# A change to a kernel

A Trainium2 kernel in Tile for eight cores. Each change is traced through the code before it is run; then its result is given, and at the end why.

## The inputs

From the reference program:

~~~python
D_MODEL = 1024
BATCH = 1
SEQ = 256
DEPTH = 1
GRID_W = 64
CTX_LEN = 256
RET_HEADS = 4
RET_QK_DIM = 256
RET_V_DIM = 512
RET_QK_W = RET_HEADS * RET_QK_DIM
RET_V_W = RET_HEADS * RET_V_DIM
RET_CHUNK = 128
CONV_W = D_MODEL
CONV_K = 3
N_BRANCH = 2
N_GROUPS = 4
EXPERTS_PER_GROUP = 8
N_EXPERTS = N_GROUPS * EXPERTS_PER_GROUP
EXPERT_HIDDEN = 512
TOP_K_IN_GROUP = 2
ROPE_BASE = 10000.0
NORM_EPS = 1e-6
GN_EPS = 1e-5
OFF_Q = 0
OFF_K = OFF_Q + RET_QK_W
OFF_V = OFF_K + RET_QK_W
OFF_G = OFF_V + RET_V_W
OFF_CB = OFF_G + RET_V_W
OFF_CC = OFF_CB + CONV_W
OFF_CH = OFF_CC + CONV_W
OFF_GATE = OFF_CH + CONV_W
PROJ_W = OFF_GATE + N_BRANCH * D_MODEL
kernel_name = "hybrid_retention_shortconv_hmoe_dit"
_drawn_inputs = setup_float32
def setup_float32(seed: int = 0) -> dict:
    key = jax.random.key(0)
    ks = jax.random.split(key, 24)
    nrm = jax.random.normal
    f32 = jnp.float32
    base_decay = -(5.0 + jnp.arange(RET_HEADS, dtype=f32)) * np.float32(np.log(2.0))
    return {
        'x': nrm(ks[0], (BATCH, SEQ, D_MODEL), f32),
        'c': nrm(ks[1], (BATCH, D_MODEL), f32),
        'ctx': nrm(ks[2], (BATCH, CTX_LEN, D_MODEL), f32),
        'c_ctx': nrm(ks[3], (D_MODEL,), f32),
        'w_mod': nrm(ks[4], (DEPTH, D_MODEL, 6 * D_MODEL), f32) * (0.5 * D_MODEL ** -0.5),
        'b_mod': nrm(ks[5], (DEPTH, 6 * D_MODEL), f32) * 0.02,
        'norm1_w': 1.0 + 0.02 * nrm(ks[6], (DEPTH, D_MODEL), f32),
        'norm2_w': 1.0 + 0.02 * nrm(ks[7], (DEPTH, D_MODEL), f32),
        'w_in': nrm(ks[8], (DEPTH, D_MODEL, PROJ_W), f32) * D_MODEL ** -0.5,
        'ret_log_decay': base_decay[None, None, :] + 0.1 * nrm(ks[9], (DEPTH, 2, RET_HEADS), f32),
        'ret_gn_w': 1.0 + 0.02 * nrm(ks[10], (DEPTH, RET_V_W), f32),
        'w_ret_o': nrm(ks[11], (DEPTH, RET_V_W, D_MODEL), f32) * RET_V_W ** -0.5,
        'conv_w': nrm(ks[12], (DEPTH, CONV_K, CONV_W), f32) * CONV_K ** -0.5,
        'w_conv_o': nrm(ks[13], (DEPTH, CONV_W, D_MODEL), f32) * CONV_W ** -0.5,
        'w_out': nrm(ks[14], (DEPTH, D_MODEL, D_MODEL), f32) * D_MODEL ** -0.5,
        'router_group_w': nrm(ks[15], (DEPTH, D_MODEL, N_GROUPS), f32) * D_MODEL ** -0.5,
        'router_group_b': 0.01 * nrm(ks[16], (DEPTH, N_GROUPS), f32),
        'router_expert_w': nrm(ks[17], (DEPTH, D_MODEL, N_EXPERTS), f32) * D_MODEL ** -0.5,
        'router_expert_b': 0.01 * nrm(ks[18], (DEPTH, N_EXPERTS), f32),
        'expert_w13': nrm(ks[19], (DEPTH, N_EXPERTS, D_MODEL, 2 * EXPERT_HIDDEN), f32) * D_MODEL ** -0.5,
        'expert_w2': nrm(ks[20], (DEPTH, N_EXPERTS, EXPERT_HIDDEN, D_MODEL), f32) * EXPERT_HIDDEN ** -0.5,
        'final_norm_w': 1.0 + 0.02 * nrm(ks[21], (D_MODEL,), f32),
    }
def setup_float32(seed=0):
    import zlib
    import numpy as np
    out = dict(_drawn_inputs(seed))
    spreads = {}
    factors = {'norm1_w': 5.032,
     'norm2_w': 18.278,
     'ret_gn_w': 64.0,
     'router_group_b': 64.0,
     'router_expert_b': 64.0,
     'final_norm_w': 7.457}
    for name, (base, spread) in spreads.items():
        noise = np.random.default_rng([zlib.crc32(name.encode()), seed]).standard_normal(out[name].shape)
        drawn = base * np.exp(spread * noise) if base else spread * noise
        out[name] = jnp.asarray(drawn.astype(out[name].dtype))
    for name, factor in factors.items():
        out[name] = (out[name] * factor).astype(out[name].dtype)
    return out
def setup_inputs():
    return {k: jnp.asarray(v).astype(jnp.bfloat16) for k, v in setup_float32(0).items()}
~~~

## The kernel

This version passes the check below. Parts that the changes do not touch are left out, as marked.

~~~python
# ... lines 1 to 4 stand in the diff
F32 = mybir.dt.float32
F16 = mybir.dt.float16
BF = mybir.dt.bfloat16
ALU = mybir.AluOpType
# ... lines 9 to 14 stand in the diff
        "c_ctx": (ALL,),
        "w_mod": (None, ALL, None),
        "ret_gn_w": (None, ALL),
        "w_ret_o": (None, ALL, None),
        "conv_w": (None, None, ALL),
        "w_conv_o": (None, None, ALL),
        "w_out": (None, None, ALL),
        "router_group_w": (None, ALL, None),
        "router_expert_w": (None, ALL, None),
        "expert_w13": (None, ALL, None, None),
        "expert_w2": (None, ALL, None, None),
        "final_norm_w": (ALL,),
    }
def rope_tables():
    inv = (10000.0 ** (-np.arange(64, dtype=np.float32) / np.float32(64))).astype(np.float32)
    p = np.arange(128) % 64
    sign = np.where(np.arange(128) < 64, -1.0, 1.0).astype(np.float32)[:, None]
    row = (np.arange(4, dtype=np.float32)[None, :] * inv[p][:, None]).astype(np.float32)
    col = (np.arange(64, dtype=np.float32)[None, :] * inv[p][:, None]).astype(np.float32)
    return np.concatenate([np.cos(row), np.sin(row) * sign, np.cos(col), np.sin(col) * sign], axis=1).astype(np.float32)
def kernel(tc, ins, outs):
    nc = tc.nc
# ... lines 37 to 50 stand in the diff
            return pp.tile([128, 1024], dt, name=name, tag="ps")
# ... lines 52 to 57 stand in the diff
        rB = T("rB", [128, 8, 256], F16)
        rC = T("rC", [128, 8, 256], F16)
# ... lines 60 to 106 stand in the diff
        sp.dma_start(out=wr[:, 0:4], in_=ins["router_group_w"][0])
        sp.dma_start(out=wr[:, 4:36], in_=ins["router_expert_w"][0])
# ... lines 109 to 125 stand in the diff
        g.affine_select(idf[:], ones[:, 0:128], pattern=[[1, 128]], compare_op=ALU.is_equal, fill=0.0, base=0, channel_multiplier=-1)
        idh = T("idh", [128, 128], F16)
        g.tensor_copy(idh[:], idf[:])
        idb = T("idb", [128, 128], BF)
        g.tensor_copy(idb[:], idf[:])
        Fd = T("Fd", [128, 256], F32)
        g.iota(Fd[:], pattern=[[1, 256]], base=0, channel_multiplier=-1, allow_small_or_imprecise_dtypes=True)
        upper = T("upper", [128, 128], BF)
        v.tensor_scalar(upper[:], Fd[:, 0:128], 0.0, None, ALU.is_gt)
        onesb = T("onesb", [128, 128], BF)
        g.memset(onesb[:], 1.0)
        io1 = T("io1", [128, 32], F32)
        g.iota(io1[:], pattern=[[1, 32]], base=1, channel_multiplier=0, allow_small_or_imprecise_dtypes=True)
        nhalf = T("nhalf", [128, 4], F32)
        v.memset(nhalf[:], -0.5)
# ... lines 141 to 147 stand in the diff
                cc.wait_inc(cc.sems[i], inc, acquire=[dst[:]])
            th = T("th", [128, 2], F32)
            s.activation(th[:], cT[:], ACTF.Tanh, scale=0.5)
            sc2 = T("sc2", [128, 2], F32)
            v.scalar_tensor_tensor(sc2[:], th[:], 1.0, cT[:], ALU.add, ALU.mult)
            sc = T("sc", [128, 2], F16)
            v.tensor_scalar(sc[:], sc2[:], 0.5, None, ALU.mult)
            psA = PS("psA")
            for jk in range(16):
                pe.matmul(psA[:, 2 * jk : 2 * jk + 2], lhsT=wmod[:, jk * 128 : (jk + 1) * 128], rhs=sc[:], start=True, stop=True)
            payA = T("payA", [128, 32], F32)
            v.tensor_copy(payA[:], psA[:, 0:32])
            exchange(0, rA, payA, "R p f -> S p R f")
            psR = PSH(BF, "psR")
            pe.transpose(psR[:, 0:69], rows[0:69, :], idb[0:69, 0:69])
            cols = T("cols", [128, 72], F32)
            v.tensor_copy(cols[:, 0:69], psR[:, 0:69])
# ... lines 165 to 200 stand in the diff
                v.tensor_scalar(t1[:, kt], t1[:, kt], lg[:, 0:1], None, ALU.mult)
                v.tensor_scalar(t2[:, kt], Fd[:], off, 0.0, ALU.add, ALU.min)
                v.scalar_tensor_tensor(t1[:, kt], t2[:, kt], nlb[:], t1[:, kt], ALU.mult, ALU.add)
                s.activation(Dm[:, kt], t1[:, kt], ACTF.Exp)
                v.tensor_scalar(t1[:, 2 + kt], Fd[:], 256.0 + off, lg[:, 0:1], ALU.add, ALU.mult)
                v.tensor_scalar(t2[:, 2 + kt], Fd[:], -256.0 + off, nlb[:], ALU.add, ALU.mult)
                s.activation(t1[:, 2 + kt], t1[:, 2 + kt], ACTF.Exp)
                s.activation(t2[:, 2 + kt], t2[:, 2 + kt], ACTF.Exp)
                g.tensor_add(Dm[:, 2 + kt], t1[:, 2 + kt], t2[:, 2 + kt])
# ... lines 210 to 231 stand in the diff
                (rope[:, 0:4].unsqueeze(2).broadcast_to([128, 4, 64]), rope[:, 4:8].unsqueeze(2).broadcast_to([128, 4, 64])),
# ... lines 233 to 240 stand in the diff
                r4 = lambda ap: ap.rearrange("p (a b) -> p a b", a=4)
# ... lines 242 to 263 stand in the diff
                ps = PS("pss")
                for m in range(2):
                    pe.matmul(ps[:, 0:256], lhsT=kT[:, m, kt * 128 : (kt + 1) * 128], rhs=qT[:, m], start=(m == 0), stop=(m == 1))
                v.scalar_tensor_tensor(P[:, kt], ps[:, 0:256], 1.0 / 16, Dm[:, kt], ALU.mult, ALU.mult)
            st6 = T("st6", [128, 2, 6], F32)
            mv = T("mv", [128, 2, 2], F32)
            payS = T("payS", [128, 2, 2], F32)
            psy = []
            for t in range(2):
                ps = PS("psy")
                for kt in range(4):
                    pe.matmul(ps[:, 0:256], lhsT=P[:, kt, t * 128 : (t + 1) * 128], rhs=vt[:, kt], start=(kt == 0), stop=(kt == 3))
                psy.append(ps)
                v.bn_stats(st6[:, t], ps[:, 0:256])
                v.bn_aggr(mv[:, t], st6[:, t])
            v.tensor_copy(payS[:, :, 0:1], mv[:, :, 0:1])
            v.scalar_tensor_tensor(payS[:, :, 1:2], mv[:, :, 0:1], 1.0, mv[:, :, 0:1], ALU.mult, ALU.mult)
            v.tensor_tensor(payS[:, :, 1:2], payS[:, :, 1:2], mv[:, :, 1:2], ALU.add)
# ... lines 282 to 302 stand in the diff
            v.tensor_tensor(tp[:, :, 1:65], psc[1][:, 0:256].rearrange("p (a b) -> p a b", a=4), cch[:].rearrange("p (a b) -> p a b", a=4), ALU.mult)
            u = EB("u", [128, 4, 64], F32)
            v.tensor_scalar(u[:], tp[:, :, 1:65], cw[:, 1:2], None, ALU.mult)
            v.scalar_tensor_tensor(u[:], tp[:, :, 0:64], cw[:, 0:1], u[:], ALU.mult, ALU.add)
            v.scalar_tensor_tensor(u[:], tp[:, :, 2:66], cw[:, 2:3], u[:], ALU.mult, ALU.add)
            payU = T("payU", [128, 256], F16)
            v.tensor_tensor(payU[:], psc[2][:, 0:256], u[:].rearrange("p a b -> p (a b)"), ALU.mult)
            exchange(2, rU, payU, "R p f -> S p R f")
            gt = T("gt", [128, 2, 256], F32)
# ... lines 312 to 354 stand in the diff
            payA2 = T("payA2", [128, 50], F32)
            v.tensor_copy(payA2[:, 0:32], psA2[:, 0:32])
            v.tensor_copy(payA2[:, 32:50].bitcast(BF), wr[:])
            exchange(4, rA2, payA2, "R p f -> S p R f")
            mB = T("mB", [128, 4, 8], F32)
            v.tensor_reduce(mB[:].rearrange("p j k -> p (j k)"), rA2[:, :, 0:32].rearrange("p r f -> p f r"), AX.X, ALU.add)
            v.tensor_tensor(mB[:], mB[:], bm[:, 2:6], ALU.add)
            a2 = T("a2", [128, 8], F32)
            v.scalar_tensor_tensor(a2[:], mB[:, 2], 1.0, n2, ALU.add, ALU.mult)
            loc = T("loc", [128, 4, 1], F32)
            v.tensor_copy(loc[:], mB[:, :, bass.ds(r_v, 1)])
            a2l = T("a2l", [128, 1], F32)
            v.tensor_copy(a2l[:], a2[:, bass.ds(r_v, 1)])
            RI = T("RI", [128, 164], F32)
            v.tensor_scalar(RI[:, 0:36], wr[:], a2l[:], 32.0, ALU.mult, ALU.mult)
            v.tensor_copy(RI[:, 36:164], idf[:])
            wrf = T("wrf", [128, 8, 36], F32)
            v.tensor_copy(wrf[:], rA2[:, :, 32:50].bitcast(BF))
            psc0 = PS("psconst")
            for k in range(8):
                pe.matmul(psc0[:, 0:36], lhsT=mB[:, 1, k : k + 1].broadcast_to([128, 128]), rhs=wrf[:, k], start=(k == 0), stop=(k == 7))
            lconst = T("lconst", [128, 36], F32)
            v.tensor_tensor(lconst[:], psc0[:, 0:36], rb[:], ALU.add)
            psg2 = PS("psg2")
            pe.matmul(psg2[:, 0:128], lhsT=loc[:, 3].broadcast_to([128, 128]), rhs=idf[:], start=True, stop=True)
            g2r = T("g2r", [128, 128], F32)
            v.tensor_copy(g2r[:], psg2[:, 0:128])
            psxT = PSH(BF, "psxT")
            for t in range(2):
# ... lines 384 to 406 stand in the diff
            mg1 = T("mg1", [128, 256], F32)
            v.tensor_tensor(mg1[:], psco[:, 0:256], gt[:, 1], ALU.mult)
            psr = PS("psr")
            for t in range(2):
                for R in range(8):
                    pe.matmul(psr[:, t * 128 : (t + 1) * 128], lhsT=rB[:, R, t * 128 : (t + 1) * 128], rhs=idh[:], start=(R == 0), stop=(R == 7))
            mg0 = T("mg0", [128, 256], F32)
            v.tensor_tensor(mg0[:], psr[:, 0:256], gt[:, 0], ALU.mult)
            payC = T("payC", [128, 256], F16)
            v.tensor_tensor(payC[:], mg0[:], mg1[:], ALU.add)
            exchange(5, rC, payC, "R p f -> S p R f")
            psm = PS("psm")
            for R in range(8):
                pe.matmul(psm[:, 0:256], lhsT=wou[:, R], rhs=rC[:, R], start=(R == 0), stop=(R == 7))
            x1T = T("x1T", [128, 256], F32)
            v.scalar_tensor_tensor(x1T[:], psm[:, 0:256], loc[:, 0], xlT[:], ALU.mult, ALU.add)
            payD = T("payD", [128, 202], F32)
            lgp = payD[:, 128:202].rearrange("p (t f) -> p t f", t=2)
            x1o = T("x1o", [128, 2, 128], F32)
            junk = T("junk", [128, 2, 128], F32)
            for t in range(2):
                ps = PS("psl")
                pe.matmul(ps[:, 0:164], lhsT=x1T[:, t * 128 : (t + 1) * 128], rhs=RI[:], start=True, stop=True)
                s.activation(junk[:, t], ps[:, 36:164], ACTF.Square, accum_out=lgp[:, t, 36:37])
                v.tensor_copy(lgp[:, t, 0:36], ps[:, 0:36])
                v.tensor_copy(payD[:, t * 64 : (t + 1) * 64].bitcast(F16), ps[:, 36:164])
                v.tensor_copy(x1o[:, t], ps[:, 36:164])
            exchange(6, rD, payD, "R p f -> S p R f")
            L = T("L", [128, 2, 37], F32)
            v.tensor_reduce(L[:].rearrange("p t f -> p (t f)"), rD[:, :, 128:202].rearrange("p r f -> p f r"), AX.X, ALU.add)
            r2 = T("r2", [128, 2, 1], F32)
            rsqrt(r2[:].rearrange("p a b -> p (a b)"), L[:, :, 36], 1024e-6, 2)
            lo = T("lo", [128, 2, 36], F32)
            for t in range(2):
                v.scalar_tensor_tensor(lo[:, t], L[:, t, 0:36], r2[:, t], lconst[:], ALU.mult, ALU.add)
            gm = T("gm", [128, 2, 1], F32)
            v.tensor_reduce(gm[:], lo[:, :, 0:4], AX.X, ALU.max)
            gmb = gm[:].broadcast_to([128, 2, 4])
# ... lines 445 to 448 left out
            v.tensor_tensor(Em[:], lo[:, :, 4:36].rearrange("p t (g e) -> p t g e", g=4), pen[:].unsqueeze(3).broadcast_to([128, 2, 4, 8]), ALU.add)
# ... lines 450 to 453 left out
            v.tensor_tensor(gd[:], lo[:, :, 0:4], gmb, ALU.subtract)
            s.activation(gd[:], gd[:], ACTF.Exp)
            gs = T("gs", [128, 2, 1], F32)
            v.tensor_reduce(gs[:], gd[:], AX.X, ALU.add)
            Emy = T("Emy", [128, 2, 4], F32)
            v.tensor_copy(Emy[:], Em[:].rearrange("p t g e -> p t (g e)")[:, :, bass.ds(r_v * 4, 4)])
            sel = T("sel", [128, 2, 4], BF)
            v.tensor_tensor(sel[:], Emy[:], m8[:, :, 1:2].broadcast_to([128, 2, 4]), ALU.is_ge)
            psk_ = PS("psrank")
# ... lines 463 to 467 left out
            v.tensor_tensor(ex[:, :, 0:4], Emy[:], m1b.broadcast_to([128, 2, 4]), ALU.subtract)
            v.tensor_tensor(ex[:, :, 4:5], m8[:, :, 1:2], m1b, ALU.subtract)
            v.tensor_scalar(ex[:], ex[:], 0.0, None, ALU.min)
            s.activation(ex[:], ex[:], ACTF.Exp)
            den = T("den", [128, 2, 1], F32)
            v.tensor_scalar(den[:], ex[:, :, 4:5], 1.0, None, ALU.add)
# ... lines 474 to 476 left out
            v.tensor_tensor(cb[:], ex[:, :, 0:4], den[:].broadcast_to([128, 2, 4]), ALU.mult)
            sid = T("sid", [128, 2, 4], F32)
            v.scalar_tensor_tensor(sid[:].rearrange("p t e -> p (t e)"), psk_[:, 0:8], 1.0, sel[:].rearrange("p t e -> p (t e)"), ALU.add, ALU.mult)
            Sl = LB("Sl", [128, 2, 4, 32], F16)
            v.tensor_tensor(Sl[:], io1[:].unsqueeze(1).unsqueeze(1).broadcast_to([128, 2, 4, 32]), sid[:].unsqueeze(3).broadcast_to([128, 2, 4, 32]), ALU.is_equal)
            Sr = LB("Sr", [128, 2, 128], F16)
            Sc = LB("Sc", [128, 2, 4, 32], F16)
            for t in range(2):
                v.tensor_scalar(Sr[:, t], Sl[:, t].rearrange("p e c -> p (e c)"), r2[:, t], 32.0, ALU.mult, ALU.mult)
            g.tensor_tensor(Sc[:], Sl[:], cb[:].unsqueeze(3).broadcast_to([128, 2, 4, 32]), ALU.mult)
            h2 = LB("h2", [128, 8, 128], BF)
            for kh in range(2):
                ps = PS("psgat")
                for kk in range(4):
                    R = kh * 4 + kk
                    for t in range(2):
                        pe.matmul(ps[:, kk * 128 : (kk + 1) * 128], lhsT=rD[:, R, t * 64 : (t + 1) * 64].bitcast(F16), rhs=Sr[:, t], start=(t == 0), stop=(t == 1))
                for kk in range(4):
                    R = kh * 4 + kk
                    if kk % 2:
                        s.activation(h2[:, R], ps[:, kk * 128 : (kk + 1) * 128], ACTF.Identity, bias=mB[:, 1, R : R + 1], scale=a2[:, R : R + 1])
                    else:
                        v.tensor_scalar(h2[:, R], ps[:, kk * 128 : (kk + 1) * 128], a2[:, R : R + 1], mB[:, 1, R : R + 1], ALU.mult, ALU.add)
            psS = PSH(F16, "psS")
            for t in range(2):
                pe.transpose(psS[:, t * 128 : (t + 1) * 128], Sc[:, t].rearrange("p e c -> p (e c)"), idh[:])
            ScT = LB("ScT", [128, 256], F16)
            s.copy(ScT[:], psS[:, 0:256])
            hid = [PS("hid0"), PS("hid1")]
            for k in range(8):
                for n in range(2):
                    for e in range(4):
# ... lines 509 to 518 stand in the diff
            psa = PSH(BF, "psa")
            for k in range(4):
# ... lines 521 to 527 stand in the diff
                for k in range(4):
                    for e in range(4):
# ... lines 530 to 536 stand in the diff
                for t in range(2):
                    ps = PS("pssc")
                    pe.matmul(ps[:], lhsT=ScT[:, t * 128 : (t + 1) * 128], rhs=Y[:, n * 512 : (n + 1) * 512], start=True, stop=True)
                    (v.tensor_copy if t else s.copy)(payE[:, 4 * n : 4 * n + 4, t, :], ps[:].rearrange("p (a b) -> p a b", a=4))
            inc = cc.remote_dma_broadcast_einops(rE[:], payE[:].rearrange("p s t d -> p s (t d)"), remote_sem=cc.sems[7], rearrange="R p S f -> S p R f")
            cc.wait_inc(cc.sems[7], inc, acquire=[rE[:]])
            psf = PS("psf")
            for R in range(8):
                pe.matmul(psf[:, 0:256], lhsT=idb[:], rhs=rE[:, R], start=(R == 0), stop=(R == 7))
            g.tensor_scalar(fnw[:], fnw[:], 32.0, None, ALU.mult)
            x2 = LB("x2", [128, 2, 128], F32)
            payF = LB("payF", [128, 130], F32)
            fsq = payF[:, 128:130]
            for t in range(2):
                v.tensor_tensor(x2[:, t], psf[:, t * 128 : (t + 1) * 128], g2r[:], ALU.mult)
                v.tensor_tensor(x2[:, t], x2[:, t], x1o[:, t], ALU.add)
                s.activation(junk[:, t], x2[:, t], ACTF.Square, accum_out=fsq[:, t : t + 1])
                v.tensor_tensor(payF[:, t * 64 : (t + 1) * 64].bitcast(BF), x2[:, t], fnw[:], ALU.mult)
            exchange(8, rF, payF, "R p f -> S p R f")
# ... lines 556 to 562 stand in the diff
            else:
                v.tensor_scalar(ot[:, t], rF[:, :, t * 64 : (t + 1) * 64].bitcast(BF), fs[:, t : t + 1], None, ALU.mult)
            sp.dma_start(out=out[0, t * 128 : (t + 1) * 128, :], in_=ot[:, t].rearrange("p r d -> p (r d)"))
~~~

## The check

Each version is built for the chip and then run in the instruction-level simulator with its race detector on. The run must end, and the outputs must be finite and agree with the reference within bounds. A version can fail by a data race, a semaphore race, a deadlock, NaN or inf, wrong values, a read of memory that it has not written, or a refusal by the build. The simulator fills memory that was never written with NaN and refuses most reads of bytes that still belong to an earlier tile. Tile gives a tile its slot at its first write; tiles of one tag take their slots in the order in which the code first writes them, while other ready work may be reordered; a deadlock over slots is found when the kernel is built.

## Change 1, to the kernel above

~~~diff
--- before.py
+++ after.py
@@ -1,4 +1,3 @@
-from contextlib import ExitStack
 import numpy as np
 import concourse.bass as bass
 from concourse import mybir
@@ -9,6 +8,7 @@
 ACTF = mybir.ActivationFunctionType
 AX = mybir.AxisListType
 ALL = ("core_a", "core_b", "hbm")
+DEPTH = 3
 def input_shard_spec():
     return {
         "c": (None, ALL),
@@ -37,14 +37,21 @@
     out = outs[0]
     v, s, g, pe, sp = nc.vector, nc.scalar, nc.gpsimd, nc.tensor, nc.sync
     GROUPS = [list(range(8))]
-    early = ExitStack()
-    late = ExitStack()
-    with tc.sbuf_pool(name="sb", bufs=1) as sb, tc.psum_pool(name="psp", bufs=8) as pp, late:
-        eb = early.enter_context(tc.sbuf_pool(name="eb", bufs=1))
-        def EB(name, shape, dt):
-            return eb.tile(shape, dt, name=name)
+    with tc.sbuf_pool(name="sb", bufs=1) as sb, tc.sbuf_pool(name="mx", bufs=1) as mx, tc.psum_pool(name="psp", bufs=8) as pp:
         def T(name, shape, dt):
             return sb.tile(shape, dt, name=name)
+        EB = LB = T
+        def MX(name, shape, dt, kb):
+            return mx.tile(shape, dt, name=name, offset=kb * 1024)
+        chain = []
+        def wload(dst, src):
+            ins_ = sp.dma_start(out=dst, in_=src)
+            if len(chain) >= DEPTH:
+                tc.add_manual_dep(
+                    ins_.ins, chain[-DEPTH].ins.name,
+                    mybir.DependencyInfo(mybir.DependencyClass.Sync, mybir.DependencyReason.DATA), reason="keep the queues short",
+                )
+            chain.append(ins_)
         def PS(name="ps"):
             return pp.tile([128, 512], F32, name=name, tag="ps")
         def PSH(dt, name="psh"):
@@ -52,6 +59,8 @@
         r_sp = sp.partition_id()
         r_v = v.partition_id()
         rA = T("rA", [128, 8, 32], F32)
+        rX = T("rX", [128, 8, 256], F16)
+        rK = T("rK", [128, 8, 256], F16)
         rA2 = T("rA2", [128, 8, 50], F32)
         rS = T("rS", [128, 8, 4], F32)
         rU = T("rU", [128, 8, 256], F16)
@@ -60,47 +69,50 @@
         rD = T("rD", [128, 8, 202], F32)
         rE = T("rE", [128, 8, 256], BF)
         rF = T("rF", [128, 8, 130], F32)
-        shared = [rA, rA2, rS, rU, rB, rC, rD, rE, rF]
+        shared = [rA, rX, rK, rA2, rS, rU, rB, rC, rD, rE, rF]
+        hx = rX[:].rearrange("p r (t k) -> p k (r t)", k=8)
+        hc = rK[:].rearrange("p r (t k) -> p k (r t)", k=8)
         cT = T("cT", [128, 2], BF)
         sp.dma_start(out=cT[:, 0:1], in_=ins["c"][0, :].unsqueeze(1))
         sp.dma_start(out=cT[:, 1:2], in_=ins["c_ctx"][:].unsqueeze(1))
-        wmod = EB("wmod", [128, 6144], BF)
+        wmod = MX("wmod", [128, 6144], BF, 32)
         sp.dma_start(out=wmod[:, 0:2048], in_=ins["w_mod"][0, :, 0:2048])
-        xs = EB("xs", [128, 4, 1024], BF)
-        sp.dma_start(out=xs[:, 0:2, :], in_=ins["x"][0].rearrange("(t p) d -> p t d", p=128))
-        sp.dma_start(out=xs[:, 2:4, :], in_=ins["ctx"][0].rearrange("(t p) d -> p t d", p=128))
+        xs = T("xs", [64, 1024], BF)
+        sp.dma_start(out=xs[0:32, :], in_=ins["x"][0, bass.ds(r_sp * 32, 32), :])
+        sp.dma_start(out=xs[32:64, :], in_=ins["ctx"][0, bass.ds(r_sp * 32, 32), :])
         rows = T("rows", [72, 128], BF)
         sp.dma_start(out=rows[0:48, :], in_=ins["b_mod"][0].rearrange("(j p) -> j p", p=128))
         sp.dma_start(out=rows[48:56, :], in_=ins["norm1_w"][0].rearrange("(j p) -> j p", p=128))
         sp.dma_start(out=rows[56:64, :], in_=ins["norm2_w"][0].rearrange("(j p) -> j p", p=128))
         sp.dma_start(out=rows[64:66, :], in_=ins["ret_gn_w"][0].rearrange("(j p) -> j p", p=128))
         sp.dma_start(out=rows[66:69, :], in_=ins["conv_w"][0])
-        rope = EB("rope", [128, 136], F32)
-        sp.dma_start(out=rope[:], in_=nc.inline_tensor(rope_tables(), name="rope_tab")[:, :])
         ld = T("ld", [128, 2], BF)
         sp.dma_start(
             out=ld[:],
             in_=ins["ret_log_decay"][0, :, bass.ds(r_sp // 2, 1)].rearrange("a b -> (a b)").partition_broadcast(128),
         )
         win = ins["w_in"][0].rearrange("(k p) n -> p k n", p=128)
-        def load_in(name, off, n):
-            t = EB(name, [128, 8, n], BF)
-            sp.dma_start(out=t[:], in_=win[:, :, bass.ds(off, n)])
+        def load_in(name, off, n, kb):
+            t = MX(name, [128, 8, n], BF, kb)
+            wload(t[:], win[:, :, bass.ds(off, n)])
             return t
         h_sp = r_sp // 2
-        wk = load_in("wk", h_sp * 256 + 1024, 256)
-        wq = load_in("wq", h_sp * 256, 256)
-        wv = load_in("wv", r_sp * 256 + 2048, 256)
-        wg = load_in("wg", r_sp * 256 + 4096, 256)
-        wcv = EB("wcv", [128, 3, 8, 128], BF)
+        wq = load_in("wq", h_sp * 256, 256, 0)
+        wk = load_in("wk", h_sp * 256 + 1024, 256, 4)
+        rope = EB("rope", [128, 136], F32)
+        sp.dma_start(out=rope[:], in_=nc.inline_tensor(rope_tables(), name="rope_tab")[:, :])
+        wv = load_in("wv", r_sp * 256 + 2048, 256, 8)
+        wg = load_in("wg", r_sp * 256 + 4096, 256, 12)
+        wcv = MX("wcv", [128, 3, 8, 128], BF, 16)
         for i, o in ((1, 7168), (2, 8192), (0, 6144)):
-            sp.dma_start(out=wcv[:, i], in_=win[:, :, bass.ds(r_sp * 128 + o, 128)])
-        wgt = EB("wgt", [128, 2, 8, 128], BF)
+            wload(wcv[:, i], win[:, :, bass.ds(r_sp * 128 + o, 128)])
+        wgt = MX("wgt", [128, 2, 8, 128], BF, 22)
         for i in range(2):
-            sp.dma_start(out=wgt[:, i], in_=win[:, :, bass.ds(r_sp * 128 + 9216 + 1024 * i, 128)])
-        wro = EB("wro", [128, 2, 1024], BF)
-        sp.dma_start(out=wro[:], in_=ins["w_ret_o"][0].rearrange("(k p) n -> p k n", p=128))
-        sp.dma_start(out=wmod[:, 2048:6144], in_=ins["w_mod"][0, :, 2048:6144])
+            wload(wgt[:, i], win[:, :, bass.ds(r_sp * 128 + 9216 + 1024 * i, 128)])
+        wro = MX("wro", [128, 2, 1024], BF, 26)
+        wload(wro[:], ins["w_ret_o"][0].rearrange("(k p) n -> p k n", p=128))
+        for i in range(2):
+            wload(wmod[:, 2048 + 2048 * i : 4096 + 2048 * i], ins["w_mod"][0, :, 2048 + 2048 * i : 4096 + 2048 * i])
         xsl = T("xsl", [128, 2, 128], BF)
         sp.dma_start(out=xsl[:], in_=ins["x"][0].rearrange("(t p) d -> p t d", p=128)[:, :, bass.ds(r_sp * 128, 128)])
         wr = T("wr", [128, 36], BF)
@@ -109,17 +121,28 @@
         rb = T("rb", [128, 36], BF)
         sp.dma_start(out=rb[:, 0:4], in_=ins["router_group_b"][0].partition_broadcast(128))
         sp.dma_start(out=rb[:, 4:36], in_=ins["router_expert_b"][0].partition_broadcast(128))
-        wco = T("wco", [128, 8, 128], BF)
-        sp.dma_start(out=wco[:], in_=ins["w_conv_o"][0].rearrange("(k p) n -> p k n", p=128))
-        wou = T("wou", [128, 8, 128], BF)
-        sp.dma_start(out=wou[:], in_=ins["w_out"][0].rearrange("(k p) n -> p k n", p=128))
         fnw = T("fnw", [128, 128], BF)
         sp.dma_start(out=fnw[:], in_=ins["final_norm_w"][:].partition_broadcast(128))
-        w13a = T("w13a", [128, 4, 2, 1024], BF)
-        def load_w13(t, k0, kn):
-            for e in range(4):
-                sp.dma_start(out=t[:, e], in_=ins["expert_w13"][0, e].rearrange("(k p) n -> p k n", p=128)[:, k0 : k0 + kn, :])
-        load_w13(w13a, 0, 2)
+        wco = T("wco", [128, 8, 128], BF)
+        wload(wco[:], ins["w_conv_o"][0].rearrange("(k p) n -> p k n", p=128))
+        wou = T("wou", [128, 8, 128], BF)
+        wload(wou[:], ins["w_out"][0].rearrange("(k p) n -> p k n", p=128))
+        w13t = [None] * 8
+        w2t = []
+        def load_w13(k):
+            w13t[k] = t = MX(f"w13_{k}", [128, 4, 1024], BF, {0: 64, 1: 72, 2: 80, 3: 88, 4: 56, 5: 48, 6: 32, 7: 40}[k])
+            for e2 in range(2):
+                wload(t[:, 2 * e2 : 2 * e2 + 2], ins["expert_w13"][0, 2 * e2 : 2 * e2 + 2, k * 128 : (k + 1) * 128, :].rearrange("e p n -> p e n"))
+        def load_w2(e):
+            t = MX(f"w2_{e}", [128, 4, 1024], BF, 8 * e)
+            w2t.append(t)
+            for n in range(2):
+                wload(
+                    t[:, :, n * 512 : (n + 1) * 512],
+                    ins["expert_w2"][0, e].rearrange("(k p) n -> p k n", p=128)[:, :, n * 512 : (n + 1) * 512],
+                )
+        for k in range(4):
+            load_w13(k)
         ones = T("ones", [128, 256], F32)
         g.memset(ones[:], 1.0)
         idf = T("idf", [128, 128], F32)
@@ -141,7 +164,7 @@
         def rsqrt(dst, src, eps, n):
             v.tensor_scalar(dst, src, eps, None, ALU.add)
             g.tensor_tensor(dst, dst, nhalf[:, 0:n], ALU.pow)
-        with tc.collective(replica_groups=GROUPS, shared_outs=[t[:] for t in shared], sems=9) as cc:
+        with tc.collective(replica_groups=GROUPS, shared_outs=[t[:] for t in shared], sems=11) as cc:
             def exchange(i, dst, src, pattern, a2a=False):
                 kw = dict(rearrange=pattern) if a2a else dict(repeat=pattern)
                 inc = cc.remote_dma_broadcast_einops(dst[:], src[:], remote_sem=cc.sems[i], **kw)
@@ -165,36 +188,46 @@
             bm = cols[:, 0:48].rearrange("p (j k) -> p j k", k=8)
             n1 = cols[:, 48:56]
             n2 = cols[:, 56:64]
+            bm1 = T("bm1", [128, 8], F32)
+            v.tensor_scalar(bm1[:], bm[:, 1], 1.0, None, ALU.add)
             gnw = cols[:, 64:66]
             cw = cols[:, 66:69]
-            ssq = T("ssq", [128, 4], F32)
-            xn = EB("xn", [128, 4, 1024], F16)
-            for t in range(4):
-                if t % 2 == 0:
-                    s.activation(xn[:, t], xs[:, t], ACTF.Square, accum_out=ssq[:, t : t + 1])
-                else:
-                    v.scalar_tensor_tensor(xn[:, t], xs[:, t], 1.0, xs[:, t], ALU.mult, ALU.mult, accum_out=ssq[:, t : t + 1])
-            rst = T("rst", [128, 4], F32)
-            rsqrt(rst[:], ssq[:], 1024e-6, 4)
-            for t in range(4):
-                v.tensor_scalar(xn[:, t], xs[:, t], rst[:, t : t + 1], 32.0, ALU.mult, ALU.mult)
-            xT = EB("xT", [128, 8, 512], F16)
-            for k2 in range(4):
-                ps = PSH(F16, "pst")
-                for kk in range(2):
-                    for t in range(4):
-                        k = 2 * k2 + kk
-                        pe.transpose(ps[:, kk * 512 + t * 128 : kk * 512 + (t + 1) * 128], xn[:, t, k * 128 : (k + 1) * 128], idh[:])
-                (s.copy if k2 % 2 else v.tensor_copy)(xT[:, 2 * k2 : 2 * k2 + 2].rearrange("p a b -> p (a b)"), ps[:])
+            ssq = T("ssq", [64, 2], F32)
+            xn = T("xn", [64, 1024], F16)
+            s.activation(xn[:, 0:512], xs[:, 0:512], ACTF.Square, accum_out=ssq[:, 0:1])
+            v.scalar_tensor_tensor(xn[:, 512:1024], xs[:, 512:1024], 1.0, xs[:, 512:1024], ALU.mult, ALU.mult, accum_out=ssq[:, 1:2])
+            rst = T("rst", [64, 1], F32)
+            v.tensor_scalar(rst[:], ssq[:, 0:1], ssq[:, 1:2], 1024e-6, ALU.add, ALU.add)
+            g.tensor_tensor(rst[:], rst[:], nhalf[0:64, 0:1], ALU.pow)
+            v.tensor_scalar(xn[:], xs[:], rst[:], 32.0, ALU.mult, ALU.mult)
+            psx = PSH(F16, "psx")
+            for k in range(8):
+                pe.transpose(psx[:, k * 64 : (k + 1) * 64], xn[:, k * 128 : (k + 1) * 128], idh[0:64, 0:64])
+            mA = T("mA", [128, 32], F32)
+            v.tensor_reduce(mA[:], rA[:].rearrange("p r f -> p f r"), AX.X, ALU.add)
+            mA4 = mA[:].rearrange("p (j k w) -> p j k w", j=2, k=8)
+            sh1 = T("sh1", [128, 8, 2], F32)
+            a1 = T("a1", [128, 8, 2], F32)
+            v.tensor_tensor(a1[:], mA4[:, 1], bm1[:].unsqueeze(2).broadcast_to([128, 8, 2]), ALU.add)
+            v.tensor_tensor(a1[:], a1[:], n1.unsqueeze(2).broadcast_to([128, 8, 2]), ALU.mult)
+            v.tensor_tensor(sh1[:], mA4[:, 0], bm[:, 0].unsqueeze(2).broadcast_to([128, 8, 2]), ALU.add)
+            px4 = psx[:, 0:512].rearrange("p (k w t) -> p w k t", k=8, w=2)
+            hm = T("hm", [128, 2, 8, 32], F32)
+            payH = T("payH", [128, 2, 256], F16)
+            for w in range(2):
+                v.tensor_tensor(hm[:, w], px4[:, w], a1[:, :, w : w + 1].broadcast_to([128, 8, 32]), ALU.mult)
+                v.tensor_tensor(payH[:, w].rearrange("p (t k) -> p k t", k=8), hm[:, w], sh1[:, :, w : w + 1].broadcast_to([128, 8, 32]), ALU.add)
+                inc = cc.remote_dma_broadcast_einops((rX, rK)[w][:], payH[:, w], remote_sem=cc.sems[9 + w], repeat="R p f -> S p R f")
+                cc.wait_inc(cc.sems[9 + w], inc, acquire=[(rX, rK)[w][:]])
             el = T("el", [128, 2], F32)
             s.activation(el[:], ld[:], ACTF.Exp)
             lg = T("lg", [128, 2], F32)
             s.activation(lg[:], el[:], ACTF.Ln, bias=1.0, scale=-1.0)
             nlb = T("nlb", [128, 1], F32)
             v.tensor_scalar(nlb[:], lg[:, 1:2], -1.0, None, ALU.mult)
-            Dm = EB("Dm", [128, 4, 256], F32)
-            t1 = EB("dt1", [128, 4, 256], F32)
-            t2 = EB("dt2", [128, 4, 256], F32)
+            Dm = MX("Dm", [128, 4, 256], F32, 52)
+            t1 = MX("dt1", [128, 4, 256], F32, 44)
+            t2 = MX("dt2", [128, 4, 256], F32, 48)
             for kt in range(2):
                 off = -128.0 * kt
                 v.tensor_scalar(t1[:, kt], Fd[:], off, 0.0, ALU.add, ALU.max)
@@ -210,22 +243,6 @@
             wrs = EB("wrs", [128, 2, 1024], F16)
             for k in range(2):
                 g.tensor_scalar(wrs[:, k], wro[:, k], gnw[:, k : k + 1], 0.5, ALU.mult, ALU.mult)
-            mA = T("mA", [128, 32], F32)
-            v.tensor_reduce(mA[:], rA[:].rearrange("p r f -> p f r"), AX.X, ALU.add)
-            mA4 = mA[:].rearrange("p (j k w) -> p j k w", j=2, k=8)
-            sh1 = T("sh1", [128, 8, 2], F32)
-            a1 = T("a1", [128, 8, 2], F32)
-            v.tensor_tensor(sh1[:], mA4[:, 0], bm[:, 0].unsqueeze(2).broadcast_to([128, 8, 2]), ALU.add)
-            v.tensor_tensor(a1[:], mA4[:, 1], bm[:, 1].unsqueeze(2).broadcast_to([128, 8, 2]), ALU.add)
-            v.scalar_tensor_tensor(a1[:], a1[:], 1.0, n1.unsqueeze(2).broadcast_to([128, 8, 2]), ALU.add, ALU.mult)
-            hT = EB("hT", [128, 8, 512], F16)
-            for k in range(8):
-                for w in range(2):
-                    o, i = hT[:, k, w * 256 : (w + 1) * 256], xT[:, k, w * 256 : (w + 1) * 256]
-                    if (2 * k + w) % 4 == 3:
-                        s.activation(o, i, ACTF.Identity, bias=sh1[:, k, w : w + 1], scale=a1[:, k, w : w + 1])
-                    else:
-                        v.tensor_scalar(o, i, a1[:, k, w : w + 1], sh1[:, k, w : w + 1], ALU.mult, ALU.add)
             kT = EB("kT", [128, 2, 512], F16)
             qT = EB("qT", [128, 2, 256], F16)
             rtab = [
@@ -233,8 +250,8 @@
                 (rope[:, 8:72].unsqueeze(1).broadcast_to([128, 4, 64]), rope[:, 72:136].unsqueeze(1).broadcast_to([128, 4, 64])),
             ]
             def do_rope(ps, m, dst, nm):
-                sw = EB(f"sw{nm}{m}", [128, 256], F32)
-                ta = EB(f"ta{nm}{m}", [128, 256], F32)
+                sw = MX(f"sw{nm}{m}", [128, 256], F32, 56 + 2 * m + (4 if nm == "k" else 0))
+                ta = MX(f"ta{nm}{m}", [128, 256], F32, 57 + 2 * m + (4 if nm == "k" else 0))
                 s.copy(sw[0:64, :], ps[64:128, 0:256])
                 s.copy(sw[64:128, :], ps[0:64, 0:256])
                 cs, sn = rtab[m]
@@ -242,22 +259,27 @@
                 v.tensor_tensor(r4(ta[:]), r4(ps[:, 0:256]), cs, ALU.mult)
                 g.tensor_tensor(r4(sw[:]), r4(sw[:]), sn, ALU.mult)
                 v.tensor_tensor(dst, ta[:], sw[:], ALU.add)
+            def hxt(t, k):
+                src = hx if t < 2 else hc
+                return src[:, k, 128 * (t % 2) : 128 * (t % 2) + 128]
+            def ht(k):
+                return hx[:, k, :]
+            for w_, dst, nm in ((wq, qT, "q"), (wk, kT, "k")):
+                for m in range(2):
+                    ps = PS("ps" + nm)
+                    for k in range(8):
+                        pe.matmul(ps[:, 0:256], lhsT=w_[:, k, m * 128 : (m + 1) * 128], rhs=ht(k), start=(k == 0), stop=(k == 7))
+                    do_rope(ps, m, dst[:, m, 0:256], nm)
             for m in range(2):
-                ps = PS("psk")
+                ps = PS("pskc")
                 for k in range(8):
-                    pe.matmul(ps[:], lhsT=wk[:, k, m * 128 : (m + 1) * 128], rhs=hT[:, k, :], start=(k == 0), stop=(k == 7))
-                do_rope(ps, m, kT[:, m, 0:256], "k")
-                s.copy(kT[:, m, 256:512], ps[:, 256:512])
-            for m in range(2):
-                ps = PS("psq")
-                for k in range(8):
-                    pe.matmul(ps[:, 0:256], lhsT=wq[:, k, m * 128 : (m + 1) * 128], rhs=hT[:, k, 0:256], start=(k == 0), stop=(k == 7))
-                do_rope(ps, m, qT[:, m], "q")
+                    pe.matmul(ps[:, 0:256], lhsT=wk[:, k, m * 128 : (m + 1) * 128], rhs=hc[:, k, :], start=(k == 0), stop=(k == 7))
+                s.copy(kT[:, m, 256:512], ps[:, 0:256])
             vt = EB("vt", [128, 4, 256], F16)
             for t in range(4):
                 ps = PS("psv")
                 for k in range(8):
-                    pe.matmul(ps[:, 0:256], lhsT=hT[:, k, t * 128 : (t + 1) * 128], rhs=wv[:, k, :], start=(k == 0), stop=(k == 7))
+                    pe.matmul(ps[:, 0:256], lhsT=hxt(t, k), rhs=wv[:, k, :], start=(k == 0), stop=(k == 7))
                 s.copy(vt[:, t], ps[:, 0:256])
             P = EB("P", [128, 4, 256], F16)
             for kt in range(4):
@@ -282,21 +304,21 @@
             payS2 = payS[:].rearrange("p a b -> p (a b)")
             inc = cc.remote_dma_broadcast_einops(rS[:], payS2, remote_sem=cc.sems[1], repeat="R p f -> S p R f")
             cc.wait_inc(cc.sems[1], inc, acquire=[rS[:]])
-            sg = EB("sg", [128, 2, 256], F16)
-            tg = EB("tg", [128, 2, 256], F32)
+            sg = MX("sg", [128, 2, 256], F16, 100)
+            tg = MX("tg", [128, 2, 256], F32, 96)
             for t in range(2):
                 ps = PS("psg")
                 for k in range(8):
-                    pe.matmul(ps[:, 0:256], lhsT=hT[:, k, t * 128 : (t + 1) * 128], rhs=wg[:, k, :], start=(k == 0), stop=(k == 7))
+                    pe.matmul(ps[:, 0:256], lhsT=hxt(t, k), rhs=wg[:, k, :], start=(k == 0), stop=(k == 7))
                 s.activation(tg[:, t], ps[:, 0:256], ACTF.Tanh, scale=0.5)
                 v.scalar_tensor_tensor(sg[:, t], tg[:, t], 1.0, ps[:, 0:256], ALU.add, ALU.mult)
             psc = []
             for i in (1, 2, 0):
                 ps = PS("psc")
                 for k in range(8):
-                    pe.matmul(ps[:, 0:256], lhsT=wcv[:, i, k, :], rhs=hT[:, k, 0:256], start=(k == 0), stop=(k == 7))
+                    pe.matmul(ps[:, 0:256], lhsT=wcv[:, i, k, :], rhs=ht(k), start=(k == 0), stop=(k == 7))
                 psc.append(ps)
-            cch = EB("cch", [128, 256], F32)
+            cch = MX("cch", [128, 256], F32, 103)
             s.copy(cch[:], psc[0][:, 0:256])
             tp = EB("tp", [128, 4, 66], F32)
             g.memset(tp[:], 0.0)
@@ -312,43 +334,9 @@
             for i in range(2):
                 ps = PS("psgt")
                 for k in range(8):
-                    pe.matmul(ps[:, 0:256], lhsT=wgt[:, i, k, :], rhs=hT[:, k, 0:256], start=(k == 0), stop=(k == 7))
+                    pe.matmul(ps[:, 0:256], lhsT=wgt[:, i, k, :], rhs=ht(k), start=(k == 0), stop=(k == 7))
                 s.activation(gt[:, i], ps[:, 0:256], ACTF.Tanh, scale=0.5)
             g.tensor_scalar(gt[:], gt[:], 1.0, 0.5, ALU.add, ALU.mult)
-            h_v = r_v // 2
-            sth = T("sth", [128, 2, 2, 2], F32)
-            v.tensor_copy(sth[:].rearrange("p a b c -> p a (b c)"), rS[:, bass.ds(h_v * 2, 2), :])
-            mst = T("mst", [128, 2, 2], F32)
-            v.tensor_tensor(mst[:], sth[:, 0], sth[:, 1], ALU.add)
-            v.tensor_scalar(mst[:], mst[:], 0.5, None, ALU.mult)
-            m2 = T("m2", [128, 2, 1], F32)
-            v.tensor_tensor(m2[:], mst[:, :, 0:1], mst[:, :, 0:1], ALU.mult)
-            rs = T("rs", [128, 2, 1], F32)
-            v.tensor_tensor(rs[:], mst[:, :, 1:2], m2[:], ALU.subtract)
-            v.tensor_scalar(rs[:], rs[:], 0.0, None, ALU.max)
-            rsqrt(rs[:].rearrange("p a b -> p (a b)"), rs[:].rearrange("p a b -> p (a b)"), 1e-5, 2)
-            yn = EB("yn", [128, 2, 256], F32)
-            yg = EB("yg", [128, 2, 256], F16)
-            for t in range(2):
-                v.tensor_scalar(yn[:, t], psy[t][:, 0:256], mst[:, t, 0:1], rs[:, t], ALU.subtract, ALU.mult)
-                v.tensor_tensor(yg[:, t], yn[:, t], sg[:, t], ALU.mult)
-            pst = PSH(F16, "psyT")
-            for e in range(2):
-                for t in range(2):
-                    pe.transpose(pst[:, e * 256 + t * 128 : e * 256 + (t + 1) * 128], yg[:, t, e * 128 : (e + 1) * 128], idh[:])
-            ygT = EB("ygT", [128, 2, 256], F16)
-            v.tensor_copy(ygT[:].rearrange("p a b -> p (a b)"), pst[:, 0:512])
-            payB = EB("payB", [128, 8, 2, 128], F16)
-            for t in range(2):
-                for n in range(2):
-                    ps = PS("psro")
-                    for e in range(2):
-                        pe.matmul(ps[:], lhsT=ygT[:, e, t * 128 : (t + 1) * 128], rhs=wrs[:, e, n * 512 : (n + 1) * 512], start=(e == 0), stop=(e == 1))
-                    o = payB[:, 4 * n : 4 * n + 4, t, :]
-                    i_ = ps[:].rearrange("p (a b) -> p a b", a=4)
-                    (v.tensor_copy if n else s.copy)(o, i_)
-            inc = cc.remote_dma_broadcast_einops(rB[:], payB[:].rearrange("p s t d -> p s (t d)"), remote_sem=cc.sems[3], rearrange="R p S f -> S p R f")
-            cc.wait_inc(cc.sems[3], inc, acquire=[rB[:]])
             psA2 = PS("psA2")
             for jk in range(32):
                 pe.matmul(psA2[:, jk : jk + 1], lhsT=wmod[:, 2048 + jk * 128 : 2048 + (jk + 1) * 128], rhs=sc[:, 0:1], start=True, stop=True)
@@ -384,23 +372,44 @@
                 pe.transpose(psxT[:, t * 128 : (t + 1) * 128], xsl[:, t], idb[:])
             xlT = T("xlT", [128, 256], F32)
             v.tensor_copy(xlT[:], psxT[:, 0:256])
-            early.close()
-            lb = late.enter_context(tc.sbuf_pool(name="lb", bufs=1, reuse_waits="tile"))
-            def LB(name, shape, dt):
-                return lb.tile(shape, dt, name=name)
-            w13l = []
-            for k2 in range(1, 4):
-                t = lb.tile([128, 4, 2, 1024], BF, name=f"w13_{k2}")
-                load_w13(t, 2 * k2, 2)
-                w13l.append(t)
-            w13t = [w13a] + w13l
-            w2 = lb.tile([128, 4, 4, 1024], BF, name="w2")
-            for n in range(2):
-                for e in range(4):
-                    sp.dma_start(
-                        out=w2[:, e, :, n * 512 : (n + 1) * 512],
-                        in_=ins["expert_w2"][0, e].rearrange("(k p) n -> p k n", p=128)[:, :, n * 512 : (n + 1) * 512],
-                    )
+            for k in (4, 5, 6, 7):
+                load_w13(k)
+            for e in range(4):
+                load_w2(e)
+            h_v = r_v // 2
+            sth = T("sth", [128, 2, 2, 2], F32)
+            v.tensor_copy(sth[:].rearrange("p a b c -> p a (b c)"), rS[:, bass.ds(h_v * 2, 2), :])
+            mst = T("mst", [128, 2, 2], F32)
+            v.tensor_tensor(mst[:], sth[:, 0], sth[:, 1], ALU.add)
+            v.tensor_scalar(mst[:], mst[:], 0.5, None, ALU.mult)
+            m2 = T("m2", [128, 2, 1], F32)
+            v.tensor_tensor(m2[:], mst[:, :, 0:1], mst[:, :, 0:1], ALU.mult)
+            rs = T("rs", [128, 2, 1], F32)
+            v.tensor_tensor(rs[:], mst[:, :, 1:2], m2[:], ALU.subtract)
+            v.tensor_scalar(rs[:], rs[:], 0.0, None, ALU.max)
+            rsqrt(rs[:].rearrange("p a b -> p (a b)"), rs[:].rearrange("p a b -> p (a b)"), 1e-5, 2)
+            yn = MX("yn", [128, 2, 256], F32, 98)
+            yg = MX("yg", [128, 2, 256], F16, 102)
+            for t in range(2):
+                v.tensor_scalar(yn[:, t], psy[t][:, 0:256], mst[:, t, 0:1], rs[:, t], ALU.subtract, ALU.mult)
+                v.tensor_tensor(yg[:, t], yn[:, t], sg[:, t], ALU.mult)
+            pst = PSH(F16, "psyT")
+            for e in range(2):
+                for t in range(2):
+                    pe.transpose(pst[:, e * 256 + t * 128 : e * 256 + (t + 1) * 128], yg[:, t, e * 128 : (e + 1) * 128], idh[:])
+            ygT = MX("ygT", [128, 2, 256], F16, 101)
+            v.tensor_copy(ygT[:].rearrange("p a b -> p (a b)"), pst[:, 0:512])
+            payB = EB("payB", [128, 8, 2, 128], F16)
+            for t in range(2):
+                for n in range(2):
+                    ps = PS("psro")
+                    for e in range(2):
+                        pe.matmul(ps[:], lhsT=ygT[:, e, t * 128 : (t + 1) * 128], rhs=wrs[:, e, n * 512 : (n + 1) * 512], start=(e == 0), stop=(e == 1))
+                    o = payB[:, 4 * n : 4 * n + 4, t, :]
+                    i_ = ps[:].rearrange("p (a b) -> p a b", a=4)
+                    (v.tensor_copy if n else s.copy)(o, i_)
+            inc = cc.remote_dma_broadcast_einops(rB[:], payB[:].rearrange("p s t d -> p s (t d)"), remote_sem=cc.sems[3], rearrange="R p S f -> S p R f")
+            cc.wait_inc(cc.sems[3], inc, acquire=[rB[:]])
             psco = PS("psco")
             for R in range(8):
                 pe.matmul(psco[:, 0:256], lhsT=wco[:, R], rhs=rU[:, R], start=(R == 0), stop=(R == 7))
@@ -509,10 +518,10 @@
                         pe.matmul(
                             hid[n][32 * e : 32 * e + 32, :],
                             lhsT=h2[:, k, 32 * e : 32 * e + 32],
-                            rhs=w13t[k // 2][:, e, k % 2, n * 512 : (n + 1) * 512],
+                            rhs=w13t[k][:, e, n * 512 : (n + 1) * 512],
                             start=(k == 0), stop=(k == 7),
                         )
-            sl = LB("sl", [128, 512], F32)
+            sl = MX("sl", [128, 512], F32, 100)
             ac = LB("ac", [128, 512], BF)
             s.activation(sl[:], hid[0][:], ACTF.Silu)
             v.tensor_tensor(ac[:], sl[:], hid[1][:], ALU.mult)
@@ -521,7 +530,7 @@
                 pe.transpose(psa[:, k * 128 : (k + 1) * 128], ac[:, k * 128 : (k + 1) * 128], idb[:])
             acT = LB("acT", [128, 4, 128], BF)
             v.tensor_copy(acT[:].rearrange("p a b -> p (a b)"), psa[:, 0:512])
-            Y = LB("Y", [128, 1024], BF)
+            Y = MX("Y", [128, 1024], BF, 102)
             payE = LB("payE", [128, 8, 2, 128], BF)
             for n in range(2):
                 psY = PS("psY")
@@ -530,7 +539,7 @@
                         pe.matmul(
                             psY[32 * e : 32 * e + 32, :],
                             lhsT=acT[:, k, 32 * e : 32 * e + 32],
-                            rhs=w2[:, e, k, n * 512 : (n + 1) * 512],
+                            rhs=w2t[e][:, k, n * 512 : (n + 1) * 512],
                             start=(k == 0), stop=(k == 3),
                         )
                 (v.tensor_copy if n else s.copy)(Y[:, n * 512 : (n + 1) * 512], psY[:])
@@ -556,7 +565,7 @@
         fs = T("fs", [128, 2], F32)
         v.tensor_reduce(fs[:], rF[:, :, 128:130].rearrange("p r f -> p f r"), AX.X, ALU.add)
         rsqrt(fs[:], fs[:], 1024e-6, 2)
-        ot = LB("ot", [128, 2, 8, 128], BF)
+        ot = MX("ot", [128, 2, 8, 128], BF, 96)
         for t in range(2):
             if t:
                 s.activation(ot[:, t], rF[:, :, t * 64 : (t + 1) * 64].bitcast(BF), ACTF.Copy, scale=fs[:, t : t + 1])
~~~

### Trace

1. Hunks in order.
- The ExitStack import goes and `DEPTH = 3` arrives.
- Pools `eb`/`lb` become `EB = LB = T` in `sb`, plus a pool `mx` placed by `offset=kb * 1024`. `wload` ties each load to the one three before it.
- Receive buffers `rX`, `rK` are added, with strided views `hx`, `hc`. `xs` shrinks to 64 rows per core.
- The `w_in` weights, `wro` and `wmod` go to `mx`. `w13` becomes eight 8 KiB tiles and `w2` four.
- `sems=11`. The norm and modulation run on each core's 64 rows and are broadcast on sems 9 and 10. `bm1` is new, and `mA`/`a1`/`sh1` move up.
- `hT`, `xT` are removed. The q, k, v, g, conv and gate matmuls read `hx`/`hc`.
- The retention-norm block moves after `psxT`, and the late loads come before it.
- `sl`, `Y`, `ot` get offsets; expert indices change.

2. Does each core load the right rows? `xs[0:32, :]` takes `bass.ds(r_sp * 32, 32)`. Core 0 gets rows 0–31, core 3 rows 96–127, core 7 rows 224–255, so the end is 256 of 256. `x` and `ctx` are absent from the printed shard entries, and the old code read all 256 rows of each. All 64 partitions are written before use.

3. Norm. Square sums go to `ssq[:, 0:1]` (ScalarE, columns 0–511) and `ssq[:, 1:2]` (VectorE, columns 512–1023). Then `v.tensor_scalar(rst[:], ssq[:, 0:1], ssq[:, 1:2], 1024e-6, ALU.add, ALU.add)` gives the whole sum plus eps: an F32 pointer scalar and an immediate, both legal. The power uses `nhalf[0:64, 0:1]`, written by the memset. The factor 32 is the root of 1024. The squares in `xn` are scratch and are overwritten in full.

4. Transposes. `xn[:, k * 128 : (k + 1) * 128]` is [64,128], the identity [64,64], the output [128,64] at columns 64k. k=0 fills 0–63, k=3 192–255, k=7 448–511: 1 KiB of one bank. The Trainium skill's PSUM page warns that 2-byte transposes write in pairs; counts are even and starts lie on multiples of 128 bytes, so every element lands at its own address.

5. Modulation. `px4` splits column 64k + 32w + t into w, k, t; w=0 is x and w=1 is ctx, matching the columns `c`, `c_ctx` of `cT`. `a1` becomes (mA + bm + 1)·n1, the old value in another order. `bm1` is written from `cols` before `a1` reads it. `hm[:, w]` takes one PSUM input and one SBUF input, and shapes are [128,8,32] on all sides. GpSimd reads no PSUM here.

6. Layout across cores. `payH[:, w]` stores element t·8+k. The receive view is `"p r (t k) -> p k (r t)"`: r steps 256, t steps 8, and 32·8 = 256, so (r t) is a single stride of 8. Token r·32+t is row r·32+t, agreeing with step 2. Spot check: token 100 is r=3, t=4, offset 768+32+k, which is sender 3's `payH` index 32+k. `hxt(3, k)` takes `hc` tokens 128–255, the old columns 384–511 of `hT`. Good.

7. Semaphores. `cc.sems[9 + w]` uses 9 and 10 of 11; indices 0–8 keep their single users. Each has its own `wait_inc` with `acquire` on its own buffer, and both buffers are in `shared`. Could payload 1 overwrite payload 0 in flight? `payH[:, 0]` and `payH[:, 1]` are disjoint halves. No local code writes `rX` or `rK`, so a fast sender overwrites nothing.

8. Matmul operands. `ht(k)` is [128,256] F16 with a 16-byte step, starting at 2k bytes: element aligned. As `lhsT` it is 128 columns with step 8. q and k outputs are 256 columns. `kT[:, m, 0:256]` comes from the rope, `kT[:, m, 256:512]` from the `pskc` group, so the whole `kT` is written before the scores.

9. The `mx` map, in KiB.
- wq 0–4, wk 4–8, wv 8–12, wg 12–16, wcv 16–22, wgt 22–26, wro 26–30.
- wmod 32–44, dt1 44–48, dt2 48–52, Dm 52–56, rope scratch 56–64 in 1 KiB pieces (q0 at 56/57, k1 at 62/63), w13_0–3 64–96.
- tg 96–98, yn 98–100, sg 100–101, ygT 101–102, yg 102–103, cch 103–104.

None of these first users overlaps another.

10. Do the second users come after the last reads in code order? w13_4 (56–64) follows the ropes. w13_5 (48–56) follows the last `Dm` read in `P`. w13_6 and w13_7 (32–48) follow `psA2`, the last reader of `wmod`. w2_0–3 (0–32) follow q/k/v/g, conv, gate and `wrs`. `sl` (100–102) follows `yg` and the `psro` matmuls; `Y` (102–104) follows the `yg` transposes and the `cch` product. `ot` (96–100) follows `tg` and `yn`. Every reuse points forward in the printed order. Since offset tiles share the pool, each second user depends on the release of the tile under it.

11. Can SP jam? The load chain makes load i wait for i−3, all earlier in code. w13_4 blocks until the ropes finish; these need wq, wk, `rope` and exchanges 0, 9, 10, all issued from earlier code. The same holds for w2_3, whose wait is on wgt and wro readers. `add_manual_dep` receives the later instruction object and the earlier one's name, an edge from later to earlier if the object is the one that depends; nothing printed contradicts that reading. No cycle appears.

12. PSUM slots. `psy` now holds two of eight through psg, three psc, psgt, psA2, psconst, psg2 and psxT. The peak needed is two psy plus three psc plus one in progress, six. psconst waits for exchange 4, which needs only psA2. The next tile, `psyT`, follows psxT, and nothing earlier waits for it.

13. Space is worth adding up. In `sb`, padded to 32 bytes: receive buffers 37952; inputs through `fnw`, wco, wou 7968; constants 3744; modulation and norm 5984; wrs through payS 11488; tp, u, payU, gt 4640; payA2 through xlT 3968; sth through payB 4224; mg1 through gm 7136; routing about 640 (partly in left-out lines); Sl through fs 11840. The sum is about 99584. With 106496 for `mx`, the total is 206080 of about 212992 bytes, some 6.7 KiB free.

14. Expert indices. `w13t[k]` is rows 128k to 128k+127 of the four local experts; `e2` = 0, 1 fills e 0–3. `h2[:, k]` carries block k, so k=0, 3 and 7 all pair correctly. Both halves of `w2t[e]` are loaded. `loc`, `r_v` and `xlT` keep their definitions, and `h_v` is defined before its moved use.

15. Weighing. No fault was met. The riskiest new access is the strided read of `hx` gathered from eight cores, closed by `cc.wait_inc(cc.sems[9 + w], inc, acquire=[(rX, rK)[w][:]])` and the stride identity in step 6. Next is offset reuse in `mx`, closed by the order in step 10. The remaining doubt is the builder's handling of offsets and the direction of the manual edge. The forecast is a pass.

Verdict before the run: it passes the check (chance of passing: 83 in 100).

### Result

The version passed the check.

## Why change 1 passed

A near version was refused by the build:

~~~text
AssertionError: matmul: the stationary operand (lhsT) lowers to [[2048, 128], [256, 4], [1, 32]], which must be a [K, M] pattern with exactly one free dimension (got 3 dims including the partition dim); slice or rearrange lhsT so its free dims merge (the compiler back end: "RHS AP can only have one free dimension")
~~~

From that version to this one (the hunks that bear on the fault; 7 others are left out):

~~~diff
--- before.py
+++ after.py
@@ -71,6 +71,6 @@
         rF = T("rF", [128, 8, 130], F32)
         shared = [rA, rX, rK, rA2, rS, rU, rB, rC, rD, rE, rF]
-        hx = rX[:].rearrange("p r (k t) -> p r k t", k=8)
-        hc = rK[:].rearrange("p r (k t) -> p r k t", k=8)
+        hx = rX[:].rearrange("p r (t k) -> p k (r t)", k=8)
+        hc = rK[:].rearrange("p r (t k) -> p k (r t)", k=8)
         cT = T("cT", [128, 2], BF)
         sp.dma_start(out=cT[:, 0:1], in_=ins["c"][0, :].unsqueeze(1))
@@ -217,5 +217,5 @@
             for w in range(2):
                 v.tensor_tensor(hm[:, w], px4[:, w], a1[:, :, w : w + 1].broadcast_to([128, 8, 32]), ALU.mult)
-                v.tensor_tensor(payH[:, w].rearrange("p (k t) -> p k t", k=8), hm[:, w], sh1[:, :, w : w + 1].broadcast_to([128, 8, 32]), ALU.add)
+                v.tensor_tensor(payH[:, w].rearrange("p (t k) -> p k t", k=8), hm[:, w], sh1[:, :, w : w + 1].broadcast_to([128, 8, 32]), ALU.add)
                 inc = cc.remote_dma_broadcast_einops((rX, rK)[w][:], payH[:, w], remote_sem=cc.sems[9 + w], repeat="R p f -> S p R f")
                 cc.wait_inc(cc.sems[9 + w], inc, acquire=[(rX, rK)[w][:]])
@@ -262,7 +262,7 @@
             def hxt(t, k):
                 src = hx if t < 2 else hc
-                return src[:, 4 * (t % 2) : 4 * (t % 2) + 4, k, :]
+                return src[:, k, 128 * (t % 2) : 128 * (t % 2) + 128]
             def ht(k):
-                return hx[:, :, k, :]
+                return hx[:, k, :]
             for w_, dst, nm in ((wq, qT, "q"), (wk, kT, "k")):
                 for m in range(2):
@@ -274,5 +274,5 @@
                 ps = PS("pskc")
                 for k in range(8):
-                    pe.matmul(ps[:, 0:256], lhsT=wk[:, k, m * 128 : (m + 1) * 128], rhs=hc[:, :, k, :], start=(k == 0), stop=(k == 7))
+                    pe.matmul(ps[:, 0:256], lhsT=wk[:, k, m * 128 : (m + 1) * 128], rhs=hc[:, k, :], start=(k == 0), stop=(k == 7))
                 s.copy(kT[:, m, 256:512], ps[:, 0:256])
             vt = EB("vt", [128, 4, 256], F16)
~~~

The place most easily broken is `hxt(t, k)`, the stationary operand of the `psv` and `psg` matmuls. It must gather 128 tokens from four senders' blocks in `rX` or `rK`.

The rule comes from the message: lhsT must be a [K, M] pattern with exactly one free dimension. The near version stored each block as `"p (k t) -> p k t"` and sliced `src[:, 4 * (t % 2) : 4 * (t % 2) + 4, k, :]`. For fixed k that is four blocks at step 256 and 32 tokens at step 1, exactly the printed `[256, 4], [1, 32]`. Since 32·1 is not 256, the two cannot merge.

This version stores `"p (t k) -> p k t"` in `payH`, so a token steps 8 elements. A sender's 32 tokens span 32·8 = 256, which is the step to the next sender. `rX[:].rearrange("p r (t k) -> p k (r t)", k=8)` therefore merges r and t into one dimension of step 8, and `src[:, k, 128 * (t % 2) : 128 * (t % 2) + 128]` is a single run of 128. Writer and reader changed together, so each token meets the right k.

The message refuses lhsT alone, though the back-end line that it quotes says "RHS AP"; whether the old `rhs` form alone would have built was not run.

On a chip. No chip run of this version is shown, and a pass in the simulator leaves that open.

The trace in hindsight. The forecast was right. Step 6 decided it: 32·8 = 256 makes "(r t) is a single stride of 8". Step 8 then counts 128 columns but never states that lhsT may have only one free dimension, so the rule itself was missed.

Step 11 is false in "these need wq, wk, `rope` and exchanges 0, 9, 10": the matmuls ahead of both ropes read `ht(k)`, hence `rX` alone, so 0 and 9 suffice; 10 fills `rK`.

Step 12 is false in "exchange 4, which needs only psA2": `payA2` also copies `wr`.

Step 13's total recounts to 99584, but its "about 640" rests partly on left-out lines. Its "wrs through payS 11488" is mislabelled: `wrs` through `payS` alone is 11392, and the other 96 bytes are `el`, `lg` and `nlb`, which stand before `wrs`. Step 11's edge direction was a guess. The pass settles, for build and simulator, the space, the offsets and the absence of a deadlock.

To carry over. When a matmul's stationary operand becomes a view gathered from several senders' blocks, lower it by hand to step and count pairs. Check that count times step of the inner dimension equals the outer step, so that one free dimension remains.
